# A change to a kernel

A Trainium2 kernel in Tile. Each change is traced through the code before it is run; then its result is given, and at the end why.

## The inputs

From the reference program:

~~~python
D_MODEL = 1024
BATCH = 1
SEQ = 256
DEPTH = 1
CHUNK = 64
N_META = 16
HEAD_DIM = 64
Q_BLOCK = 128
POOL_WINDOWS = (2, 4, 8, 16)
N_POOL_GROUPS = 4
POOL_WIDTH = D_MODEL // 4
POOL_GROUP = POOL_WIDTH // N_POOL_GROUPS
FOX_HEADS = (3 * D_MODEL // 8) // HEAD_DIM
FOX_WIDTH = FOX_HEADS * HEAD_DIM
SB_HEADS = (3 * D_MODEL // 8) // HEAD_DIM
SB_WIDTH = SB_HEADS * HEAD_DIM
MIX_WIDTH = POOL_WIDTH + FOX_WIDTH + SB_WIDTH
IN_WIDTH = POOL_WIDTH + 3 * FOX_WIDTH + FOX_HEADS + 3 * SB_WIDTH
IN_SPLITS = (
    POOL_WIDTH,
    POOL_WIDTH + FOX_WIDTH,
    POOL_WIDTH + 2 * FOX_WIDTH,
    POOL_WIDTH + 3 * FOX_WIDTH,
    POOL_WIDTH + 3 * FOX_WIDTH + FOX_HEADS,
    POOL_WIDTH + 3 * FOX_WIDTH + FOX_HEADS + SB_WIDTH,
    POOL_WIDTH + 3 * FOX_WIDTH + FOX_HEADS + 2 * SB_WIDTH,
)
D_FF = ((8 * D_MODEL // 3 + 255) // 256) * 256
EPS = 1e-6
MIX_WIDTH_2 = D_MODEL
CONV_WIDTH = MIX_WIDTH_2 // 2
CONV_GROUPS = 8
CONV_K = 3
MLSTM_HEADS = 4
CHUNK_2 = 128
def setup_inputs(seed=0):
    out = dict(first_inputs(seed))
    for name, value in second_inputs(seed + 1).items():
        if name != "x":
            out[name + "_2"] = value
    return out
def setup_inputs(seed=0):
    import zlib
    import numpy as np
    out = dict(_drawn_inputs(seed))
    spreads = {}
    factors = {'conv_b_2': 5.061, 'gate_i_bias_2': 8.0, 'mlstm_norm_2': 3.255, 'norm_ffn2_post_2': 3.669}
    for name, (base, spread) in spreads.items():
        noise = np.random.default_rng([zlib.crc32(name.encode()), seed]).standard_normal(out[name].shape)
        drawn = base * np.exp(spread * noise) if base else spread * noise
        out[name] = __import__('jax').numpy.asarray(drawn.astype(out[name].dtype))
    for name, factor in factors.items():
        out[name] = (out[name] * factor).astype(out[name].dtype)
    return out
~~~

## The kernel

This version passes the check below. Parts that the changes do not touch are left out, as marked.

~~~python
from contextlib import ExitStack
import numpy as np
import concourse.bass as bass
import concourse.tile as tile
from concourse import mybir
from concourse._compat import with_exitstack
F32 = mybir.dt.float32
F32R = mybir.dt.float32r
AF = mybir.ActivationFunctionType
ALU = mybir.AluOpType
AX = mybir.AxisListType
PSUM = bass.MemoryType.PSUM
D = 1024
NM = 16
S = 256
T = NM + S
FF = 2816
# ... lines 18 to 20 left out
_C = {}
def _consts():
    p = np.arange(128)[:, None]
    cols = []
    def add(name, a):
        full = np.zeros((128, a.shape[1]), np.float32)
        full[: a.shape[0]] = a
        at = sum(c.shape[1] for c in cols)
        _C[name] = (at, a.shape[1])
        cols.append(full)
# ... lines 31 to 55 left out
    add("nsel2", sel)
    j = np.arange(-128, 256)[None, :]
    add("le", (j <= p))
    x = np.arange(128)[None, :]
    z = np.zeros((128, 128))
    add("mge", np.concatenate([z + NEG, np.where(x >= p, 0.0, NEG), z], 1))
    add("mle", np.concatenate([z, np.where(x <= p, 0.0, NEG), z + NEG], 1))
# ... lines 63 to 68 stand in the diff
        self.extra, self.turn = None, 0
    def put(self, name, ap):
        if name in self.dbg:
            self.nc.sync.dma_start(self.dbg[name], ap)
    def bank(self, name):
        return self.ps.tile([128, 512], F32, tag="b", name=name)
    def c(self, name, rows=128, lo=0, n=None):
        at, w = _C[name]
# ... lines 77 to 86 stand in the diff
        else:
            self.nc.vector.scalar_tensor_tensor(out, src, scale, hi.bitcast(F32), op0=ALU.mult, op1=ALU.subtract)
    def mm3(self, out, l, r, start, stop, skip=False):
        (lh, ll), (rh, rl) = l, r
        mm = self.nc.tensor.matmul
        mm(out, lh, rh, start=start, stop=False, skip_group_check=skip)
        mm(out, lh, rl, start=False, stop=False, skip_group_check=skip)
        mm(out, ll, rh, start=False, stop=stop, skip_group_check=skip)
    def unit(self, srcs, K, C, later=None):
        per = min(K, 1024 // C)
        subs = []
        for k0 in range(0, K, per):
            n = per * C
            raw = self.wraw.tile([128, 1024], F32, tag="raw", name="raw")
            rv = raw[:, :n].rearrange("p (k c) -> p k c", k=per)
            for c0, c1, src in srcs:
                self.nc.sync.dma_start(rv[:, :, c0:c1], src[:, k0 : k0 + per, :])
            sub = self.wsub
            if self.extra is not None:
                self.turn = (self.turn + 1) % 16
# ... lines 107 to 113 stand in the diff
                later.append(split)
            subs.append((h, l))
        def get(k):
            h, l = subs[k // per]
            o = (k % per) * C
            return h[:, o : o + C], l[:, o : o + C]
        return get
    def narrow(self, pool, src, C):
        raw = pool.tile([128, 8, C], F32, name="nraw")
        self.nc.sync.dma_start(raw, src)
        h = pool.tile([128, 8, C], F32R, name="nh")
        l = pool.tile([128, 8, C], F32R, name="nl")
        self.hi(h, raw)
        self.lo(l, raw, h)
        return lambda k: (h[:, k, :], l[:, k, :])
    def rows(self, w, k0, K, c0, C):
        return w[k0 * 128 : (k0 + K) * 128, c0 : c0 + C].rearrange("(k p) c -> p k c", p=128)
    def gain(self, v):
        t = self.gpool.tile([128, D], F32, tag="gain", name="gain")
        self.nc.gpsimd.dma_start(t, v.to_broadcast([128, D]))
        return t
    def rstd(self, ss, n=1):
        nc = self.nc
        ms = self.small.tile([128, n], F32, tag=f"ms{n}", name="ms")
        nc.vector.tensor_scalar(ms, ss, 1.0 / D, EPS, op0=ALU.mult, op1=ALU.add)
        r = self.small.tile([128, n], F32, tag=f"rs{n}", name="rs")
        nc.gpsimd.tensor_tensor(r, ms, self.mhalf[:, 0:1], op=ALU.pow)
# ... lines 141 to 147 stand in the diff
        if len(parts) == 2:
            self.nc.vector.tensor_tensor(ss[:, 0:1], ss[:, 0:1], ss[:, 1:2], op=ALU.add)
        return ss[:, 0:1]
    def to_T(self, src, at, n=128):
        nc = self.nc
        per = 8 if n < 64 else 4
        for k0 in range(0, 8, per):
            tp = self.bank("tp").rearrange("p (k n) -> p k n", k=per)[:, :, :n]
            for k in range(per):
                nc.tensor.transpose(tp[:, k, :], src[:n, (k0 + k) * 128 : (k0 + k + 1) * 128], self.c("ident", n, 0, n))
            dst = self.xh[:, k0 : k0 + per, at : at + n]
            self.hi(dst, tp)
            self.lo(self.xl[:, k0 : k0 + per, at : at + n], tp, dst)
    def x(self, k, half):
        o = NM + 128 * half
        return self.xh[:, k, o : o + 128], self.xl[:, k, o : o + 128]
    def setup(self):
        nc, tc, ctx = self.nc, self.tc, self.ctx
        pool = lambda name, bufs, **k: ctx.enter_context(tc.tile_pool(name=name, bufs=bufs, **k))
        self.ps = pool("ps", 8, space=PSUM)
        self.cp = pool("cp", 1)
        self.small = pool("small", 4)
        self.gpool = pool("gp", 2)
        self.wraw = pool("wraw", 4)
        self.wsub = pool("wsub", 6)
        self.res = pool("res", 1)
        self.xh = self.cp.tile([128, 8, T], F32R, name="xh")
        self.xl = self.cp.tile([128, 8, T], F32R, name="xl")
        self.work = pool("work", 2)
        self.const = self.cp.tile([128, _RAT], F32, name="const")
        self.mhalf = self.cp.tile([128, 1], F32, name="mhalf")
        nc.vector.memset(self.mhalf, -0.5)
        nc.scalar.preload_act_table_set("natural_log_exp_and_others")
        self.epst = self.cp.tile([128, 1], F32, name="epst")
        nc.vector.memset(self.epst, EPS)
        self.onet = self.cp.tile([128, 1], F32, name="onet")
        nc.vector.memset(self.onet, 1.0)
# ... lines 185 to 197 stand in the diff
        for v in ("pool_scale", "fox_out_gain", "sb_out_gain", "conv_b_2", "conv_w_2"):
            src = r128(a[v]) if v != "conv_w_2" else a[v].rearrange("o j (t p) -> (o j t) p", p=128)
            n = src.shape[0]
            nc.sync.dma_start(vr[at : at + n, :], src)
            setattr(self, "at_" + v, at)
            at += n
        tp = self.bank("tpv")
        nc.tensor.transpose(tp[:, :24], vr, self.c("ident", 24, 0, 24))
        self.vec = self.cp.tile([128, 24], F32, name="vec")
# ... lines 207 to 210 left out
    def logsig(self, pool, z, shape, tag):
        nc = self.nc
        t = pool.tile(shape, F32, tag=tag, name=tag + "t")
        nc.scalar.activation(t, z, AF.Abs)
        nc.scalar.activation(t, t, AF.Exp, scale=-1.0)
        nc.scalar.activation(t, t, AF.Ln, bias=self.onet[: shape[0]])
# ... lines 217 to 223 stand in the diff
            pool = lambda name, bufs=1: mix.enter_context(tc.tile_pool(name=name, bufs=bufs))
            bp = pool("b1")
            bw = pool("b1w", 2)
            mm = lambda *a_, **k_: nc.tensor.matmul(*a_, skip_group_check=True, **k_)
            meta = self.gpool.tile([128, D], F32, tag="gain", name="meta")[:NM]
            g1 = self.gpool.tile([128, D], F32, tag="gain", name="gain")
            nc.sync.dma_start(xs[0], a["x"][0:128, :])
            nc.scalar.dma_start(meta, a["meta_tokens"])
            nc.sync.dma_start(g1, a["norm1"].to_broadcast([128, D]))
            nc.scalar.dma_start(self.const[:, :128], a["const"][:, :128])
            nc.sync.dma_start(xs[1], a["x"][128:256, :])
            win = a["w_in"]
            splits = []
            wpool = self.unit([(0, 256, self.rows(win, 0, 8, 0, 256))], 8, 256, splits)
            with tc.manual_schedule(engines={mybir.EngineType.Activation, mybir.EngineType.DVE}):
# ... lines 239 to 266 stand in the diff
                for k in range(8):
                    wh, wl = get(k)
                    self.mm3(ps[:m, : T - n0], (wh[:, c0 : c0 + m], wl[:, c0 : c0 + m]),
                             (xh[:, k, n0:], xl[:, k, n0:]), k == 0, k == 7)
                return ps[:m, : T - n0]
            def wu(c0, C):
                return self.unit([(0, C, self.rows(win, 0, 8, c0, C))], 8, C)
            def split2(name, ps, m, n, scale=1.0, bufs=1):
                h = bp.tile([m, n], F32R, tag=name + "h", name=name + "h", bufs=bufs)
                l = bp.tile([m, n], F32R, tag=name + "l", name=name + "l", bufs=bufs)
                self.hi(h, ps, scale)
                self.lo(l, ps, h, None if scale == 1.0 else scale)
                return h, l
            yh = bp.tile([128, 8, S], F32R, name="y1h")
            yl = bp.tile([128, 8, S], F32R, name="y1l")
            def qkv(c0):
                for i in range(5):
                    C = 256 if i < 4 else 128
                    get = wu(c0 + 256 * i, C)
                    for j in range(C // 128):
                        t = 2 * i + j
                        ps = proj(get, 128 * j, 128, NM if t < 3 else 0)
# ... lines 289 to 292 left out
                        else:
                            v = bp.tile([128, T], F32, tag="vT", name="vT", bufs=4)
# ... lines 295 to 297 left out
            for t in range(2):
                for p in range(2):
                    pair = []
                    for x in "hl":
                        v = bp.tile([128, 192], F32R, name=f"vp{x}{t}{p}")
                        nc.gpsimd.memset(v.bitcast(F32), 0.0)
                        pair.append(v)
                    vpad[t, p] = pair
            def zeroed(nm):
                pair = []
                for x in "hl":
                    t = bp.tile([128, 512], F32R, name=nm + x)
                    nc.gpsimd.memset(t[:, 0:128].bitcast(F32), 0.0)
                    pair.append(t)
# ... lines 312 to 314 left out
            def vpads(vT, nm, p, joint):
                tiles = []
                tp = self.bank("tpv")
                for t in range(2):
                    nc.tensor.transpose(tp[:, 128 * t : 128 * t + 128], vT[:, NM + 128 * t : NM + 128 * (t + 1)], self.c("ident"))
# ... lines 320 to 323 left out
                nc.gpsimd.tensor_copy(vm[0:64, o : o + 16], vT[0:64, 0:NM])
                nc.gpsimd.tensor_copy(vm[64:128, o + 16 : o + 32], vT[64:128, 0:NM])
                nc.tensor.transpose(tp[:w, 256:384], vm, self.c("ident"))
                for t in range(2):
                    vh, vl = vpad[t, p % 2]
                    src = tp[:, 128 * t : 128 * t + 128].rearrange("p (i c) -> p i c", i=2)
                    dst = lambda x: x.rearrange("p (i c) -> p i c", c=64)[:, 0::2, :]
                    self.hi(dst(vh), src)
                    self.lo(dst(vl), src, dst(vh))
                    tiles.append((vh, vl))
                return tiles, split2(f"vmT{p}", tp[:w, 256:384], w, 128)
            def av(o, i, vt, pth, ptl, first):
                for t in (1, 0):
                    vh, vl = vt[t]
                    sl = slice(0, 256) if t else slice(256, 512)
                    self.mm3(o, (vh[:, 64 * i : 64 * i + 128], vl[:, 64 * i : 64 * i + 128]),
                             (pth[:, sl], ptl[:, sl]), first and t == 1, False, True)
            def headnorm1(o):
                sq = bw.tile([128, S], F32, tag="sq", name="sq")
                nc.scalar.activation(sq, o, AF.Square)
                return sq
            def headnorm2(o, sq, gain, k):
# ... lines 346 to 349 left out
                nc.scalar.activation(r, r, AF.Exp, scale=-0.5)
                y = bw.tile([128, S], F32, tag="sq", name="y")
                nc.vector.scalar_tensor_tensor(y, o, gain, r, op0=ALU.mult, op1=ALU.mult)
                self.hi(yh[:, k, :], y)
                self.lo(yl[:, k, :], y, yh[:, k, :])
            pw = bp.tile([128, 2, 128], F32, name="pw")
# ... lines 356 to 360 left out
            def pool_u(t):
# ... lines 362 to 366 left out
                for step in range(2 + 2 * t):
# ... lines 368 to 372 left out
                    if step >= 2 * t:
                        q = slice(0, 64) if step == 2 * t else slice(64, 128)
                        nc.vector.scalar_tensor_tensor(d[q], cur[q, NM:], 1.0 / w, u[q, NM:], op0=ALU.mult, op1=ALU.subtract)
                U[t] = d
            def pool_w(t):
                ps = self.bank("pl")
                nc.tensor.matmul(ps[:, :S], pw[:, t, :], U[t], start=True, stop=True)
                sc = self.col("pool_scale", t)
                nc.scalar.activation(yh[:, t, :], ps[:, :S], AF.Copy, scale=sc)
# ... lines 382 to 388 stand in the diff
            z = bw.tile([6, T], F32, tag="hr", name="flz")
            nc.vector.tensor_scalar(z, fl, fb, None, op0=ALU.add)
            lf = self.logsig(bw, z, [6, T], "P21")
            fox, sb = [], []
            ftiles = qkv(256)
            fox.append(next(ftiles))
            self.constants()
            pool_weights()
            for _ in range(2):
                fox.append(next(ftiles))
            lts = []
            lt = bp.tile([128, 3, 2, 128], F32R, tag="ltkm", name="lt")
            nc.gpsimd.memset(lt.bitcast(F32), 0.0)
            for i, (t0, n) in enumerate(((0, NM), (NM, 128), (NM + 128, 128))):
# ... lines 403 to 405 left out
                src = tp[:n, None, :6].to_broadcast([n, 4, 6])
                self.hi(pair[0][:n, :, 0:6], src)
                self.lo(pair[1][:n, :, 0:6], src, pair[0][:n, :, 0:6])
                lts.append((pair, n, t0))
            for _ in range(2):
                fox.append(next(ftiles))
# ... lines 412 to 416 left out
            C = bp.tile([102, T], F32R, name="C")
            self.hi(C, cps[:102, :T])
            for j in (32, 96):
                self.lo(C[j : j + 6], cps[j : j + 6, :T], C[j : j + 6])
# ... lines 421 to 424 left out
            def f_scores(h):
# ... lines 426 to 432 left out
                sl = slice(64 * i, 64 * i + 64)
                for half in range(2):
# ... lines 435 to 437 left out
                    self.mm3(sp[:, :T], (qh[sl, qs], ql[sl, qs]), (kh[sl], kl[sl]), True, False)
# ... lines 439 to 442 left out
                    nc.vector.tensor_tensor_reduce(s_[:, :w], sp[:, :w], self.c("causal", 128, T - w, w), 1.0, -3e38,
                                                   op0=ALU.add, op1=ALU.max, accum_out=mx)
                    nc.vector.tensor_scalar(mx, mx, -1.0, None, op0=ALU.mult)
                    sm = self.small.tile([128, 1], F32, tag="sm", name="sm")
                    nc.scalar.activation(s_[:, :w], s_[:, :w], AF.Exp, bias=mx, accum_out=sm)
                    nc.vector.reciprocal(sm, sm)
                    nc.vector.tensor_scalar(P2[half][:, i, :], s_[:, NM:w], sm, None, op0=ALU.mult)
                    nc.vector.tensor_scalar(PM[half][:, i, :], s_[:, :NM], sm, None, op0=ALU.mult)
            def f_transpose(h):
# ... lines 452 to 458 left out
                self.hi(pth[:, 128:512], tp[:, :384])
                self.lo(ptl[:, 128:512], tp[:, :384], pth[:, 128:512])
                if i:
# ... lines 462 to 464 left out
                    pmh = bw.tile([32, S], F32R, tag="pmh", name="pmh", bufs=1)
                    pml = bw.tile([32, S], F32R, tag="pml", name="pml", bufs=1)
                    self.hi(pmh, tp[:32, :S])
                    self.lo(pml, tp[:32, :S], pmh)
# ... lines 469 to 482 left out
            T_ = lambda: sb.append(next(stiles))
# ... lines 484 to 514 left out
            km2 = bp.tile([128, 2, 3, 96], F32R, tag="ltkm", name="km")
            nc.gpsimd.memset(km2.bitcast(F32), 0.0)
            for x in range(2):
                km = km2[:, x]
                for p in range(3):
                    for i in range(2):
                        sl = slice(64 * i, 64 * i + 64)
                        at = 16 * (2 * p + i)
                        nc.gpsimd.tensor_copy(km[sl, p, at : at + 16], sb[3 + p][x][sl, 0:NM].bitcast(F32))
                kms.append(km)
            G = {}
            def softplus(z, m, n, tag):
                t = bw.tile([m, n], F32, tag=tag, name="spl")
                nc.scalar.activation(t, z, AF.Abs)
                nc.scalar.activation(t, t, AF.Exp, scale=-1.0)
# ... lines 530 to 532 left out
            def s_meta():
# ... lines 534 to 537 left out
                h_ = bp.tile([96, S], F32R, tag="sMh", name="sMh")
                l_ = bp.tile([96, S], F32R, tag="sMl", name="sMl")
                self.hi(h_, s_)
                self.lo(l_, s_, h_)
# ... lines 542 to 545 left out
            def s_scores(h):
                p, i = divmod(h, 2)
                (qh, ql), (kh, kl) = sb[p], sb[3 + p]
                sl = slice(64 * i, 64 * i + 64)
                z = self.bank("sz")
                for t in (1, 0):
                    zz = z[:, 0:256] if t else z[:, 256:512]
                    ks = slice(NM + 128 * t, NM + 128 * t + 128)
                    self.mm3(zz, (kh[sl, ks], kl[sl, ks]), (qh[sl], ql[sl]), t == 1, False, True)
# ... lines 555 to 561 left out
                self.lo(sl_[:, 128:512], s_, sh[:, 128:512])
            def s_later(h):
# ... lines 564 to 576 left out
                self.lo(al[:, 128:512], e, ah[:, 128:512])
# ... lines 578 to 582 left out
            def s_metaexp():
                e = bw.tile([96, S], F32, tag="hr", name="eM")
                nc.scalar.activation(e, G["zM"], AF.Exp)
                h_ = bp.tile([96, S], F32R, tag="sMh", name="eMh")
                l_ = bp.tile([96, S], F32R, tag="sMl", name="eMl")
                self.hi(h_, e)
                self.lo(l_, e, h_)
# ... lines 590 to 612 left out
            for p in range(3):
                s_norm(p)
            self.put("yh", yh.bitcast(F32))
            self.put("yl", yl.bitcast(F32))
            acc = self.outproj(a["w_out"], yh, yl, range(8))
            for half in range(2):
# ... lines 619 to 625 stand in the diff
        def part(half, i):
            if not 0 <= i < 8:
                return
            k = order[i]
            if half == 0:
                got[i] = self.unit([(0, D, self.rows(w, k, 1, 0, D))], 1, D)
            wh, wl = got[i](0)
            hs = slice(128 * half, 128 * half + 128)
            for n in range(2):
                sl = slice(512 * n, 512 * n + 512)
                self.mm3(acc[half][n], (yh[:, k, hs], yl[:, k, hs]), (wh[:, sl], wl[:, sl]), i == 0, i == 7)
        for i in range(8 + LAG):
# ... lines 638 to 644 stand in the diff
        if True:
            gus, dns, ps, gs, gT, acc, rstd = {}, {}, {}, {}, {}, [None, None], [None, None]
            def load_gu(c):
                if c < NCH:
                    gus[c] = self.unit([(0, 256, self.rows(wg, 0, 8, 256 * c, 256)),
                                        (256, 512, self.rows(wu, 0, 8, up0 + 256 * c, 256))], 8, 512)
            def load_dn(c):
                if 0 <= c < NCH:
                    dns[c] = self.unit([(0, D, self.rows(wd, 2 * c, 2, 0, D))], 2, D)
            def gate_up(half, c, part):
                if not 0 <= c < NCH:
                    return
                if part == 0:
                    ps[half] = self.bank("gu")
                b = ps[half]
                for k in range(4 * part, 4 * part + 4):
                    self.mm3(b, self.x(k, half), gus[c](k), k == 0, k == 7)
                if part == 0:
                    return
                sg = fp.tile([128, 256], F32, tag="sg", name="sg")
                nc.scalar.activation(sg, b[:, 0:256], AF.Silu, scale=rstd[half])
                g = fp.tile([128, 256], F32, tag="g", name="g")
                nc.vector.scalar_tensor_tensor(g, b[:, 256:512], rstd[half], sg, op0=ALU.mult, op1=ALU.mult)
                gs[half] = g
            def transpose(half, c):
                if not 0 <= c < NCH:
                    return
                tp = self.bank("gtp")
                for j in range(2):
                    nc.tensor.transpose(tp[:, 128 * j : 128 * j + 128], gs[half][:, 128 * j : 128 * j + 128], self.c("ident"))
                gh = fp.tile([128, 256], F32R, tag="gh", name="gh")
                gl = fp.tile([128, 256], F32R, tag="gl", name="gl")
                self.hi(gh, tp[:, :256])
                self.lo(gl, tp[:, :256], gh)
                gT[half] = gh, gl
            def down(half, c):
                if not 0 <= c < NCH:
                    return
                if c == 0:
                    acc[half] = [self.bank("acc") for _ in range(2)]
                gh, gl = gT[half]
                for j in range(2):
                    wh, wl = dns[c](j)
                    js = slice(128 * j, 128 * j + 128)
                    for n in range(2):
                        sl = slice(512 * n, 512 * n + 512)
# ... lines 691 to 733 stand in the diff
        if scale != 1.0:
            nc.vector.tensor_scalar(r, r, scale, None, op0=ALU.mult)
        t = self.work.tile([128, D], F32, tag="xn", name="pt")
        for n in range(2):
# ... lines 738 to 744 stand in the diff
        with mix:
# ... lines 746 to 752 stand in the diff
            nc.gpsimd.dma_start(gb[:, 8:16], a["gate_f_bias_2"].to_broadcast([128, 8]))
            hg = bp.tile([128, 512], F32, name="hg")
            nc.gpsimd.dma_start(hg, a["mlstm_norm_2"].to_broadcast([128, 512]))
            z = bp.tile([128, 2, 16], F32, name="gz")
            sgo = [bp.tile([128, 512], F32, name=f"sgo{h}") for h in range(2)]
            vx = [bp.tile([128, 4, 129], F32, name=f"vx{h}") for h in range(2)]
            def tokmajor(ps, get, C, half, ks=range(8)):
                for k in ks:
                    self.mm3(ps[:, :C], self.x(k, half), get(k), k == 0, k == 7)
            def gates(half):
                ps = self.bank("tg")
                tokmajor(ps, gg, 16, half)
                nc.vector.tensor_tensor(z[:, half, :], ps[:, :16], gb, op=ALU.add)
            def values(half):
                ps = self.bank("tv")
                tokmajor(ps, gv, 512, half)
                nc.gpsimd.memset(vx[half][:, :, 128:129], 1.0)
                nc.scalar.copy(vx[half][:, :, 0:128], ps.rearrange("p (h c) -> p h c", h=4))
            def outgate(half, ps):
                nc.scalar.activation(sgo[half], ps, AF.Sigmoid)
# ... lines 773 to 791 stand in the diff
                for k in range(8):
                    wh, wl = get(k)
                    self.mm3(ps[:, :S], (wh[:, c0 : c0 + 128], wl[:, c0 : c0 + 128]),
                             (self.xh[:, k, NM:], self.xl[:, k, NM:]), k == 0, k == 7)
                return ps[:, :S]
            lf = self.logsig(bw, z[:, :, 8:16], [128, 2, 8], "lf")
            lw = [bp.tile([128, 2, 2, 36], F32R, name=f"lw{i}") for i in range(2)]
            liw = bp.tile([128, 2, 36], F32, name="liw")
# ... lines 800 to 802 left out
            for d in range(2):
                cs = slice(32 * d, 32 * d + 4)
                src = lf[:, :, 4 * d : 4 * d + 4]
                self.hi(lw[0][:, :, d, cs], src)
                self.lo(lw[1][:, :, d, cs], src, lw[0][:, :, d, cs])
                nc.vector.tensor_copy(liw[:, :, cs], z[:, :, 4 * d : 4 * d + 4])
            qk = []
            R = bp.tile([128, S], F32, name="R")
            MU = bp.tile([128, S], F32R, name="MU")
            rt = bp.tile([128, 2, 100], F32, name="rt")
            def qk_tiles(u):
                get = self.unit([(0, 256, self.rows(w, 0, 8, 1536 + 256 * u, 256))], 8, 256)
                for j in range(2):
                    ps = featmajor(get, 128 * j)
                    h = bp.tile([128, S], F32R, name=f"qk{u}{j}h")
                    l = bp.tile([128, S], F32R, name=f"qk{u}{j}l")
                    self.hi(h, ps, 1.0 if u else 0.125)
                    self.lo(l, ps, h, None if u else 0.125)
                    qk.append((h, l))
            def gate_rows():
# ... lines 823 to 833 left out
                bT = bp.tile([36, S], F32, name="bT")
# ... lines 835 to 837 left out
                mus = [bp.tile([36, S], F32, name=f"mu{i}") for i in range(2)]
# ... lines 839 to 851 left out
                nc.scalar.activation(R[64:100], R[64:100], AF.Exp, scale=-1.0)
                nc.gpsimd.memset(MU.bitcast(F32), 0.0)
                self.hi(MU[0:36], mu)
                self.lo(MU[64:100], mu, MU[0:36])
# ... lines 856 to 860 left out
            hsum = [bp.tile([128, 4, 128], F32, name=f"hs{i}") for i in range(2)]
            M = {}
            def m_scores(h):
                p, sl = h // 2, slice(64 * (h % 2), 64 * (h % 2) + 64)
                (qh, ql), (kh, kl) = qk[p], qk[2 + p]
                sc = self.bank("sc")
                for c in range(2):
                    ks = slice(128 * c, 128 * c + 128)
                    self.mm3(sc[:, 256 * c : 256 * c + 256], (kh[sl, ks], kl[sl, ks]), (qh[sl], ql[sl]), c == 0, c == 1)
                ss = bw.tile([128, 512], F32, tag="ss", name="ssc")
                nc.scalar.copy(ss, sc)
                for d in range(2):
                    e = self.bank("pe")
                    for c in range(2):
                        ec = e[:, 256 * c : 256 * c + 256]
                        mm(ec, self.c("nsel2", 100, 4 * d + h, 1).to_broadcast([100, 128]), MU[0:100], start=c == 0, stop=False)
# ... lines 877 to 879 left out
                    for c in range(2):
# ... lines 881 to 886 left out
                        nc.vector.tensor_tensor(pt_[:, r0:r1], pt_[:, r0:r1], ss[:, r0:r1], op=ALU.mult)
                    M[h, d] = pt_
            def m_av(h):
                for c in range(2):
# ... lines 891 to 905 left out
                    nc.scalar.activation(hf, nd[:, 0:128], AF.Copy, scale=dn[:, 0:1])
                    nc.vector.scalar_tensor_tensor(hsum[c][:, h, :], nd[:, 256:384], dn[:, 1:2], hf, op0=ALU.mult, op1=ALU.add)
            yh = bp.tile([128, 8, S], F32R, name="y2h")
            yl = bp.tile([128, 8, S], F32R, name="y2l")
            Y = {}
            def m_norm():
                for c in range(2):
                    s4 = self.small.tile([128, 4], F32, tag="s4", name="s4")
                    for h in range(4):
                        nc.scalar.activation(bw.tile([128, 128], F32, tag="hf", name="junk"), hsum[c][:, h, :], AF.Square, accum_out=s4[:, h : h + 1])
                    nc.vector.tensor_scalar(s4, s4, 1.0 / 128, EPS, op0=ALU.mult, op1=ALU.add)
# ... lines 917 to 919 left out
                    for h in range(4):
                        hs_ = slice(128 * h, 128 * h + 128)
                        nc.vector.scalar_tensor_tensor(ym[:, hs_], hsum[c][:, h, :], r4[:, h : h + 1], sgo[c][:, hs_], op0=ALU.mult, op1=ALU.mult)
                    Y[c] = ym
            def m_out():
                for c in range(2):
# ... lines 926 to 929 left out
                    self.hi(yh[:, 4:8, dst], tp)
                    self.lo(yl[:, 4:8, dst], tp, yh[:, 4:8, dst])
            def conv():
                for u in range(2):
                    cs, ys = [], []
                    for part, c0 in enumerate((512, 1024, 0)):
                        get = self.unit([(0, 256, self.rows(w, 0, 8, c0 + 256 * u, 256))], 8, 256)
                        for j in range(2):
                            t = 2 * u + j
                            ps = featmajor(get, 128 * j)
                            if part == 0:
                                c = bw.tile([128, S], F32, tag=f"cg{j}", name="cg")
                                nc.scalar.copy(c, ps)
                                cs.append(c)
                            elif part == 1:
                                up = bw.tile([128, S + 2], F32, tag="cu", name="cu")
                                nc.gpsimd.memset(up[:, 0:1], 0.0)
                                nc.gpsimd.memset(up[:, S + 1 : S + 2], 0.0)
                                nc.vector.tensor_tensor(up[:, 1 : S + 1], ps, cs[j], op=ALU.mult)
                                y = bw.tile([128, S], F32, tag=f"cy{j}", name="cy")
                                nc.vector.tensor_scalar(y, up[:, 0:S], self.col("conv_w_2", t), self.col("conv_b_2", t), op0=ALU.mult, op1=ALU.add)
                                for x in (1, 2):
                                    nc.vector.scalar_tensor_tensor(y, up[:, x : x + S], self.col("conv_w_2", 4 * x + t), y, op0=ALU.mult, op1=ALU.add)
                                ys.append(y)
                            else:
                                y = ys[j]
                                nc.vector.tensor_tensor(y, y, ps, op=ALU.mult)
                                self.hi(yh[:, t, :], y)
                                self.lo(yl[:, t, :], y, yh[:, t, :])
# ... lines 959 to 963 left out
            for _ in range(3):
# ... lines 965 to 981 left out
            for _ in cv:
                pass
            m_out()
            self.put("y2h", yh.bitcast(F32))
            self.put("y2l", yl.bitcast(F32))
            acc = self.outproj(a["w_mix_out_2"], yh, yl, (4, 5, 6, 7, 0, 1, 2, 3))
# ... lines 988 to 993 stand in the diff
        xs = []
# ... lines 995 to 1043 stand in the diff
        Kern(ctx, tc, a, out, dbg).run()
_INS = [
    "x", "meta_tokens", "norm1", "w_in", "forget_bias", "pool_w", "pool_scale", "fox_out_gain", "sb_out_gain",
    "w_out", "norm2", "w_gate", "w_up", "w_down", "final_norm", "norm_ffn1_pre_2", "norm_ffn1_post_2",
    "w_ffn1_in_2", "w_ffn1_out_2", "norm_mix_pre_2", "norm_mix_post_2", "w_mix_in_2", "conv_w_2", "conv_b_2",
    "gate_i_bias_2", "gate_f_bias_2", "mlstm_norm_2", "w_mix_out_2", "norm_ffn2_pre_2", "norm_ffn2_post_2",
    "w_ffn2_in_2", "w_ffn2_out_2",
]
_KEEP = ("conv_w_2", "norm1")
def _aps(nc, inputs):
    arrays, args = {}, {}
    for name in _INS + ["const"]:
        v = _CONST if name == "const" else np.ascontiguousarray(inputs[name])
        arrays[f"in_{name}_dram"] = v
        ap = nc.dram_tensor(f"in_{name}_dram", v.shape, mybir.dt.from_np(v.dtype), kind="ExternalInput").ap()
        if name == "final_norm":
            ap = ap.rearrange("(o n) -> o n", o=1)
        elif len(v.shape) >= 3 and name != "conv_w_2":
# ... lines 1062 to 1064 left out
def kernel(**inputs):
# ... lines 1066 to 1069 left out
    out = nc.dram_tensor("out_0_dram", (1, S, D), F32, kind="ExternalOutput").ap()
# ... lines 1071 to 1074 left out
~~~

## The check

Each version is built for the chip and then run in the instruction-level simulator with its race detector on. The run must end, and the outputs must be finite and agree with the reference within bounds. A version can fail by a data race, a semaphore race, a deadlock, NaN or inf, wrong values, a read of memory that it has not written, or a refusal by the build. The simulator fills memory that was never written with NaN and refuses most reads of bytes that still belong to an earlier tile. Tile gives a tile its slot at its first write; tiles of one tag take their slots in the order in which the code first writes them, while other ready work may be reordered; a deadlock over slots is found when the kernel is built.

## Change 1, to the kernel above

~~~diff
--- before.py
+++ after.py
@@ -63,6 +63,7 @@
     return np.concatenate(cols, 1).astype(np.float32)
 _CONST = _consts()
 _RAT = _C["identr"][0]
+_MAT = _C["nsel2"][0]
 class Kern:
     def __init__(self, ctx, tc, a, out, dbg=None, stop=None):
         self.ctx, self.tc, self.nc, self.a, self.out, self.dbg = ctx, tc, tc.nc, a, out, dbg or {}
@@ -77,10 +78,18 @@
         n = w if n is None else n
         if at < _RAT:
             return self.const[:rows, at + lo : at + lo + n]
-        at -= _RAT
-        return self.constr[:rows, at + lo : at + lo + n]
+        t, at = (self.constr, at - _RAT) if at < _MAT else (self.constm, at - _MAT)
+        return t[:rows, at + lo : at + lo + n]
+    def constants_r(self, pool, name, c0, c1):
+        t = pool.tile([128, c1 - c0], F32R, name=name)
+        for i in range(c0, c1, 1024):
+            w = min(1024, c1 - i)
+            tmp = self.wraw.tile([128, 1024], F32, tag="raw", name="ctmp")
+            self.nc.sync.dma_start(tmp[:, :w], self.a["const"][:, i : i + w])
+            self.nc.vector.tensor_copy(t[:, i - c0 : i - c0 + w], tmp[:, :w])
+        return t
     def hi(self, out, src, scale=1.0):
-        self.nc.scalar.activation(out, src, AF.Copy, scale=scale)
+        return self.nc.scalar.activation(out, src, AF.Copy, scale=scale)
     def lo(self, out, src, hi, scale=None):
         if scale is None:
             self.nc.vector.tensor_tensor(out, src, hi.bitcast(F32), op=ALU.subtract)
@@ -107,7 +116,7 @@
                 sub = self.wsub if self.turn in (0, 3, 6, 8, 11, 13) else self.extra
             h = sub.tile([128, 1024], F32R, tag="wh", name="wh")
             l = sub.tile([128, 1024], F32R, tag="wl", name="wl")
-            split = lambda h=h[:, :n], l=l[:, :n], raw=raw[:, :n]: (self.hi(h, raw), self.lo(l, raw, h))
+            split = lambda h=h[:, :n], l=l[:, :n], raw=raw[:, :n]: (self.hi(h, raw), self.lo(l, raw, h))[0]
             if later is None:
                 split()
             else:
@@ -141,7 +150,7 @@
         return r
     def sumsq(self, parts):
         ss = self.small.tile([128, 2], F32, tag="ss", name="ss")
-        junk = self.work.tile([128, D], F32, tag="xn", name="junk")
+        junk = self.work.tile([128, D], mybir.dt.bfloat16, tag="junk", name="junk", bufs=1)
         for i, src in enumerate(parts):
             w = src.shape[1]
             self.nc.scalar.activation(junk[:, w * i : w * i + w], src, AF.Square, accum_out=ss[:, i : i + 1])
@@ -185,13 +194,7 @@
     def constants(self):
         nc, a = self.nc, self.a
         nc.sync.dma_start(self.const[:, 128:], a["const"][:, 128:_RAT])
-        c1 = _CONST.shape[1]
-        self.constr = self.cp.tile([128, c1 - _RAT], F32R, name="constr")
-        for i in range(_RAT, c1, 1024):
-            w = min(1024, c1 - i)
-            tmp = self.wraw.tile([128, 1024], F32, tag="raw", name="ctmp")
-            nc.sync.dma_start(tmp[:, :w], a["const"][:, i : i + w])
-            nc.vector.tensor_copy(self.constr[:, i - _RAT : i - _RAT + w], tmp[:, :w])
+        self.constr = self.constants_r(self.cp, "constr", _RAT, _MAT)
         vr = self.cp.tile([24, 128], F32, name="vr")
         r128 = lambda v: v.rearrange("o (t p) -> (o t) p", p=128)
         at = 0
@@ -217,7 +220,7 @@
         r = pool.tile(shape, F32, tag=tag, name=tag + "r")
         nc.vector.scalar_tensor_tensor(r, z, 0.0, t, op0=ALU.min, op1=ALU.subtract)
         return r
-    def block1_mix(self, xs):
+    def block1_mix(self, xs, done):
         nc, tc, a = self.nc, self.tc, self.a
         mix = ExitStack()
         with mix:
@@ -239,28 +242,30 @@
                 todo = {}
                 def stats(i, src, n):
                     ss = self.small.tile([128, 1], F32, tag="ss1", name="ss")
-                    xn = self.work.tile([128, D], F32, tag="xn", name="xn1")
-                    nc.scalar.activation(xn[:n], src, AF.Square, accum_out=ss[:n])
+                    junk = self.wraw.tile([128, D], F32, tag="raw", name="junk")
+                    nc.scalar.activation(junk[:n], src, AF.Square, accum_out=ss[:n])
                     nc.vector.tensor_scalar(ss[:n], ss[:n], 1.0 / D, EPS, op0=ALU.mult, op1=ALU.add)
                     r = self.small.tile([128, 1], F32, tag="rs1", name="rs")
                     nc.gpsimd.tensor_tensor(r[:n], ss[:n], self.mhalf[:n], op=ALU.pow)
-                    todo[i] = src, n, r, xn
+                    todo[i] = src, n, r
                 def scaled(i):
-                    src, n, r, xn = todo[i]
+                    src, n, r = todo[i]
+                    xn = self.work.tile([128, D], F32, tag="xn", name="xn1")
                     for j in range(2):
                         sl = slice(512 * j, 512 * j + 512)
                         nc.vector.scalar_tensor_tensor(xn[:n, sl], src[:, sl], r[:n], g1[:n, sl], op0=ALU.mult, op1=ALU.mult)
+                    return xn
                 stats(0, xs[0], 128)
                 stats(2, meta, NM)
-                scaled(0)
-                scaled(2)
-                self.to_T(todo[0][3], NM)
-                self.to_T(todo[2][3], 0, NM)
+                x0 = scaled(0)
+                xm = scaled(2)
                 stats(1, xs[1], 128)
-                scaled(1)
+                self.to_T(x0, NM)
+                self.to_T(xm, 0, NM)
+                x1 = scaled(1)
                 splits[0]()
-                self.to_T(todo[1][3], NM + 128)
-                splits[1]()
+                self.to_T(x1, NM + 128)
+                tail = splits[1]()
             xh, xl = self.xh, self.xl
             def proj(get, c0, m, n0):
                 ps = self.bank("pj")
@@ -382,7 +387,8 @@
                 nc.vector.scalar_tensor_tensor(yl[:, t, :], ps[:, :S], sc, yh[:, t, :].bitcast(F32), op0=ALU.mult, op1=ALU.subtract)
             pool_u(0)
             pool_u(1)
-            gl = self.narrow(bp, self.rows(win, 0, 8, 1408, 6), 6)
+            with tc.issue_after(tail.ins):
+                gl = self.narrow(bp, self.rows(win, 0, 8, 1408, 6), 6)
             fl = proj(gl, 0, 6, 0)
             fb = bp.tile([6, 1], F32, name="fb")
             nc.sync.dma_start(fb, a["forget_bias"].rearrange("o h -> h o"))
@@ -619,7 +625,7 @@
                 for n in range(2):
                     sl = slice(512 * n, 512 * n + 512)
                     nc.vector.tensor_tensor(xs[half][:, sl], xs[half][:, sl], acc[half][n], op=ALU.add)
-        return xs
+                done(half)
     def outproj(self, w, yh, yl, order):
         acc = [[self.bank("acc") for _ in range(2)] for _ in range(2)]
         got = {}
@@ -638,7 +644,7 @@
             part(0, i)
             part(1, i - LAG)
         return acc
-    def ffn(self, pre, wg, wu, wd, up0, done):
+    def ffn(self, xn, wg, wu, wd, up0, done):
         nc, tc = self.nc, self.tc
         NCH = FF // 256
         fp = self.fp
@@ -691,43 +697,53 @@
                         self.mm3(acc[half][n], (gh[:, js], gl[:, js]), (wh[:, sl], wl[:, sl]), c == 0 and j == 0, c == NCH - 1 and j == 1)
                 if c == NCH - 1:
                     done(half, acc[half])
-            rstd[0] = pre(0)
-            for c in range(NCH + 1):
+            def pre(half):
+                t, rstd[half] = xn[half]
+                self.to_T(t, NM + 128 * half)
+            pre(0)
+            L = NCH - 1
+            for c in range(NCH):
                 load_gu(c)
                 gate_up(0, c, 0)
                 load_dn(c - 1)
-                if c < NCH:
-                    transpose(0, c - 1)
-                    gate_up(0, c, 1)
-                    down(0, c - 1)
-                else:
-                    transpose(0, c - 1)
+                transpose(0, c - 1)
+                gate_up(0, c, 1)
+                down(0, c - 1)
                 if c == 1:
-                    rstd[1] = pre(1)
-                gate_up(1, c - 1, 0)
-                if c == NCH:
-                    down(0, c - 1)
-                transpose(1, c - 2)
-                gate_up(1, c - 1, 1)
-                down(1, c - 2)
-            transpose(1, NCH - 1)
-            down(1, NCH - 1)
-    def gained(self, h, g, half):
+                    pre(1)
+                if c < L:
+                    gate_up(1, c - 1, 0)
+                    transpose(1, c - 2)
+                    gate_up(1, c - 1, 1)
+                    down(1, c - 2)
+            load_dn(L)
+            gate_up(1, L - 1, 0)
+            transpose(1, L - 2)
+            transpose(0, L)
+            gate_up(1, L - 1, 1)
+            down(1, L - 2)
+            down(0, L)
+            gate_up(1, L, 0)
+            transpose(1, L - 1)
+            gate_up(1, L, 1)
+            down(1, L - 1)
+            transpose(1, L)
+            down(1, L)
+    def gained(self, h, g):
         nc = self.nc
         xn = self.work.tile([128, D], F32, tag="xn", name="xn")
         for j in range(2):
             sl = slice(512 * j, 512 * j + 512)
             nc.vector.tensor_tensor(xn[:, sl], h[:, sl], g[:, sl], op=ALU.mult)
-        self.to_T(xn, NM + 128 * half)
-        return self.rstd(self.sumsq([h]))
-    def normed(self, h, g, half):
+        return xn, self.rstd(self.sumsq([h]))
+    def normed(self, h, g):
         nc = self.nc
         r = self.rstd(self.sumsq([h]))
         xn = self.work.tile([128, D], F32, tag="xn", name="xn")
         for j in range(2):
             sl = slice(512 * j, 512 * j + 512)
             nc.vector.scalar_tensor_tensor(xn[:, sl], h[:, sl], r, g[:, sl], op0=ALU.mult, op1=ALU.mult)
-        self.to_T(xn, NM + 128 * half)
+        return xn
     def post(self, x, banks, g, scale):
         nc = self.nc
         r = self.rstd(self.sumsq(banks))
@@ -738,7 +754,7 @@
             sl = slice(512 * n, 512 * n + 512)
             nc.vector.scalar_tensor_tensor(t[:, sl], banks[n], r, g[:, sl], op0=ALU.mult, op1=ALU.mult)
             nc.vector.tensor_tensor(x[:, sl], x[:, sl], t[:, sl], op=ALU.add)
-    def mixer2(self, xs):
+    def mixer2(self, xs, xn, done):
         nc, tc, a = self.nc, self.tc, self.a
         mix = ExitStack()
         mm = nc.tensor.matmul
@@ -746,7 +762,6 @@
             pool = lambda name, bufs=1: mix.enter_context(tc.tile_pool(name=name, bufs=bufs))
             bp = pool("b2")
             bw = pool("b2w", 2)
-            gm = self.gain(a["norm_mix_pre_2"])
             w = a["w_mix_in_2"]
             gb = bp.tile([128, 16], F32, name="gb")
             nc.gpsimd.dma_start(gb[:, 0:8], a["gate_i_bias_2"].to_broadcast([128, 8]))
@@ -773,19 +788,19 @@
                 nc.gpsimd.tensor_tensor(sgo[half], sgo[half], hg, op=ALU.mult)
             gg = self.narrow(bp, self.rows(w, 0, 8, 3072, 16), 16)
             gv = self.unit([(0, 512, self.rows(w, 0, 8, 2048, 512))], 8, 512)
-            self.normed(xs[0], gm, 0)
+            self.to_T(xn[0], NM)
             values(0)
-            self.normed(xs[1], gm, 1)
+            self.constm = self.constants_r(bp, "constm", _MAT, _CONST.shape[1])
             go = self.unit([(0, 512, self.rows(w, 0, 8, 2560, 512))], 8, 512)
             po = [self.bank("to") for _ in range(2)]
-            tokmajor(po[0], go, 512, 0, range(4))
+            tokmajor(po[0], go, 512, 0)
+            outgate(0, po[0])
+            gates(0)
+            self.to_T(xn[1], NM + 128)
             values(1)
-            tokmajor(po[0], go, 512, 0, range(4, 8))
-            outgate(0, po[0])
             tokmajor(po[1], go, 512, 1)
             outgate(1, po[1])
             tc.keep_in_program_order(nc.scalar.preload_act_table_set("natural_log_exp_and_others"))
-            gates(0)
             gates(1)
             def featmajor(get, c0):
                 ps = self.bank("fm")
@@ -988,6 +1003,7 @@
             g = self.gain(a["norm_mix_post_2"])
             for half in range(2):
                 self.post(xs[half], acc[half], g, 1.0)
+                done(half)
     def run(self):
         nc, a, tc = self.nc, self.a, self.tc
         self.setup()
@@ -995,49 +1011,52 @@
         for half in range(2):
             x = self.res.tile([128, D], F32, name=f"x{half}")
             xs.append(x)
-        self.block1_mix(xs)
-        for half in range(2):
-            self.put(f"h1_{half}", xs[half])
-        g2 = self.gain(a["norm2"])
-        gf = []
+        xn, gain = {}, {}
         ffn = ExitStack()
+        def named(name):
+            if name not in gain:
+                gain[name] = self.gain(a[name])
+            return gain[name]
         def open_ffn():
             self.fp = ffn.enter_context(tc.tile_pool(name="ffn", bufs=2))
             self.extra = ffn.enter_context(tc.tile_pool(name="wsub2", bufs=9))
         def close_ffn():
             self.extra = None
             ffn.close()
-        open_ffn()
-        def done(half, banks):
+        def after_mix1(half):
+            self.put(f"h1_{half}", xs[half])
+            xn[half] = self.gained(xs[half], named("norm2"))
+        def after_ffn(half, banks):
             x = xs[half]
-            if not gf:
-                gf.append(self.gain(a["final_norm"]))
             for n in range(2):
                 sl = slice(512 * n, 512 * n + 512)
                 nc.vector.tensor_tensor(x[:, sl], x[:, sl], banks[n], op=ALU.add)
             r = self.rstd(self.sumsq([x]))
             for n in range(2):
                 sl = slice(512 * n, 512 * n + 512)
-                nc.vector.scalar_tensor_tensor(x[:, sl], x[:, sl], r, gf[0][:, sl], op0=ALU.mult, op1=ALU.mult)
+                nc.vector.scalar_tensor_tensor(x[:, sl], x[:, sl], r, named("final_norm")[:, sl], op0=ALU.mult, op1=ALU.mult)
             self.put(f"h2_{half}", x)
-        self.ffn(lambda half: self.gained(xs[half], g2, half), a["w_gate"], a["w_up"], a["w_down"], 0, done)
-        for n in (1, 2):
-            g = self.gain(a[f"norm_ffn{n}_pre_2"])
-            gp = []
-            def done(half, banks):
-                if not gp:
-                    gp.append(self.gain(a[f"norm_ffn{n}_post_2"]))
-                self.post(xs[half], banks, gp[0], 0.5)
-                self.put(f"h{2 * n + 1}_{half}", xs[half])
-                if n == 2:
-                    nc.sync.dma_start(self.out[128 * half : 128 * half + 128, :], xs[half])
-            self.ffn(lambda half: self.gained(xs[half], g, half), a[f"w_ffn{n}_in_2"], a[f"w_ffn{n}_in_2"], a[f"w_ffn{n}_out_2"], FF, done)
-            close_ffn()
-            if n == 1:
-                self.mixer2(xs)
-                open_ffn()
-                for half in range(2):
-                    self.put(f"h4_{half}", xs[half])
+            xn[half] = self.gained(x, named("norm_ffn1_pre_2"))
+        def after_ffn1(half, banks):
+            self.post(xs[half], banks, named("norm_ffn1_post_2"), 0.5)
+            self.put(f"h3_{half}", xs[half])
+            xn[half] = self.normed(xs[half], named("norm_mix_pre_2"))
+        def after_mix2(half):
+            self.put(f"h4_{half}", xs[half])
+            xn[half] = self.gained(xs[half], named("norm_ffn2_pre_2"))
+        def after_ffn2(half, banks):
+            self.post(xs[half], banks, named("norm_ffn2_post_2"), 0.5)
+            self.put(f"h5_{half}", xs[half])
+            nc.sync.dma_start(self.out[128 * half : 128 * half + 128, :], xs[half])
+        self.block1_mix(xs, after_mix1)
+        open_ffn()
+        self.ffn(xn, a["w_gate"], a["w_up"], a["w_down"], 0, after_ffn)
+        self.ffn(xn, a["w_ffn1_in_2"], a["w_ffn1_in_2"], a["w_ffn1_out_2"], FF, after_ffn1)
+        close_ffn()
+        self.mixer2(xs, xn, after_mix2)
+        open_ffn()
+        self.ffn(xn, a["w_ffn2_in_2"], a["w_ffn2_in_2"], a["w_ffn2_out_2"], FF, after_ffn2)
+        close_ffn()
 @with_exitstack
 def tile_two_blocks(ctx: ExitStack, tc: tile.TileContext, a, out, dbg=None):
     with tc.manual_schedule(engines={mybir.EngineType.PE}):
~~~

### Trace

1. Hunks in order.
- `_MAT` added; `c()` splits the F32R constants into `constr` [_RAT,_MAT) and `constm` [_MAT,end); `constants_r` loads through tag "raw".
- `hi` and the split lambda return the ACT instruction.
- `sumsq`: junk moves from tag "xn" to tag "junk", bf16, bufs=1.
- `block1_mix`: stats junk moves to "raw" (4 slots); `xn1` is made in `scaled`; `narrow` sits under `issue_after(tail.ins)`; `done(half)` is called after the residual add.
- `ffn`: takes `xn`; the tail is unrolled by hand.
- `gained`/`normed` return the "xn" tile (work, 2 slots); `to_T` moves to the consumer.
- `mixer2`: `gm` removed, `constm` loaded in `bp`, projections reordered.
- `run`: callbacks, gains through `named` (tag "gain", 2 slots).

2. Constants. `nsel2`, `le`, `mge`, `mle` and any later names now resolve to `self.constm`, first assigned in `mixer2` after `values(0)`. Is one read earlier? Printed block 1 code reads `ident` and `causal`. `causal` is added in lines 31 to 55, before `nsel2`, so its offset is below `_MAT`. The printed read of `nsel2` is in `m_scores`, after the load and inside `with mix`. The other constant reads of block 1 are left out.

3. Opening, "raw" slots. `wpool` is `unit(..., 8, 256, splits)`: per = 4, two raw tiles A and B, held until `splits[0]`, `splits[1]`. Three junks follow: J0, J2, J1. Slots: A, B, J0, J2; J1 needs a release. J0 has a single accessor, its own Square, earlier on ACT, so the slot frees with no dependence on later work. Raw loads of later units are written after J1 by tag order. `[128, D]` F32 equals the 4 KiB slot size.

4. Opening, "xn". x0 and xm take both slots. `scaled(1)` on DVE needs the x0 slot, freed by the transposes of `to_T(x0, NM)`, traced before it and dependent only on `scaled(0)` and `ident`. Second-bank `lo` ops of that `to_T` precede `scaled(1)` on DVE. No cycle forms. `narrow` after `tail` is an ordering edge on ACT to an earlier instruction; `tail` is the return of `hi`.

5. `sumsq` junk. ACT Square writes bf16 to SBUF, offsets 0 and 512 elements, with an fp32 `accum_out`. The Trainium skill, "ScalarE activation tables: per-element evaluation and per-set limits", states that the accumulator adds the fp32 results, so the sum does not depend on the junk dtype. The junk is never read; each new junk waits for the prior Square on the same engine. Growth is 2 KiB per partition, against `constm` leaving `cp` for `bp`. A total cannot be formed.

6. "xn" after mix 1. `after_mix1(0)` writes G0, `after_mix1(1)` writes G1; the opening tiles are long read. In `ffn`, `pre(0)` reads G0 at the start and `pre(1)` reads G1 at c = 1. `to_T` overwrites `xh` columns 16..143 after all mix-1 projections in program order, and Tile tracks that overwrite.

7. First FFN to second. `down(0, 10)` calls `after_ffn(0)`, which writes G0' to the free slot but does not touch `xh`. `gate_up(1, 10, ·)` reads `x(k, 1)`, columns 144..271, still the old half 1. `after_ffn(1)` writes G1'. Two live tiles, two slots; both read in the next `ffn`. The `rstd` tiles (tag "rs1", 4 slots): order r0, rstd0', r1, rstd1', while old rstd[1] is last read in `gate_up(1,10,1)`. At rstd0' the live set is old rstd1, r0, rstd0': three. In the next FFN two are held and `post`/`normed` make short-lived ones: at most four.

8. `after_ffn1`, the tightest case. `post(0)` writes t (slot a) and its DVE add reads it. `normed(0)` writes N0 (slot b), held to `mixer2`. `post(1)` writes t' to slot a, released by the DVE add of half 0. `normed(1)` writes N1 to slot a after the add of half 1, directly before on DVE. Does anything need a third slot while N0, N1 are held? `sumsq` no longer uses the tag. In `mixer2`, `to_T(xn[0], NM)` and `to_T(xn[1], NM + 128)` free both before `post`. `after_mix2` repeats the pattern: t, G0, t', G1.

9. "gain" slots. `norm2` is written after meta and g1, read early. In `after_ffn(0)`: `final_norm` then `norm_ffn1_pre_2`, two slots; `norm2` was last read in `after_mix1(1)`. Both are read again in `after_ffn(1)`, cached by `named`. `after_ffn1(0)`: post and `norm_mix_pre_2`, two slots, predecessors finished in the earlier FFN. `mixer2`: `norm_mix_post_2` plus `norm_ffn2_pre_2`; finally `norm_ffn2_post_2`. Never three at once. The DMAs sit on the GpSimd queue next to the `pow` ops; each waits on reads traced earlier.

10. FFN tail, NCH = 11, L = 10. In-loop c = 0: `gate_up(1,-1)` and `transpose(1,-2)` return at once. c = 1: `pre(1)` precedes `gate_up(1,0,0)`. c = 9: half 1 has gate_up to 8, down to 7. c = 10: half 0 gate_up 10, down 9; `dns[9]` loaded. Tail: `gate_up(1,9,0)`; `transpose(1,8)` reads gs[1] = g(1,8), not yet replaced; `transpose(0,10)` reads g(0,10); `gate_up(1,9,1)`; `down(1,8)` uses gT[1] of chunk 8; `down(0,10)`; then chunks 9 and 10 of half 1 in the same pattern. Every chunk is covered once, start at c = 0, stop at c = 10.

11. Tail slots. Tag "g" (2): g(1,8), g(0,10) are both read before g(1,9). Tags "gh"/"gl" (2): gT(1,8), gT(0,10) are consumed by `down(1,8)`, `down(0,10)` before gT(1,9). PSUM: 4 acc, one gu, two gtp: 7 of 8. Weights, 15 subs: at `load_dn(10)` live are gus[9], gus[10] (4 each) and dns[8], [9], [10] (2 each): 14. The old code held 12 there, but 14 in-loop at `load_dn(c-1)`: gus[c-1], gus[c], dns[c-3..c-1]. Does the split into pools of 6 and 9 fit? The 14 are consecutive allocations except that dns[8] is followed by gus[9]... order: gus9, dns8, gus10, dns9, dns10, consecutive. Turns 0,3,6,8,11,13 go to `wsub`; the 14 live drop two adjacent turns, at most one of them `wsub` and at least one `extra`: at most 6 and at most 9. It fits. The in-loop count of the old code includes dns[c-3] ahead of gus[c-1], also 14 consecutive.

12. `mixer2`. `gv` holds 4 subs until `values(1)`; `go` needs 4; `wsub` has 6 with `extra` None. PE order: `values(0)`, `tokmajor(po[0], go, 512, 0)` over k = 0..7, then `values(1)`. per = 2, so go subs cover k pairs: go0, go1 take slots 5, 6; go2 (k = 4,5) needs a slot held by a `gv` sub. Those are released only by `values(1)`, or go0 by `tokmajor(po[1])`, both later on PE, which runs under `manual_schedule(engines={PE})`. The old code closed this with `range(4)`, then `values(1)`, then `range(4, 8)`; that split is removed. `close_ffn()` sets `self.extra = None` before `mixer2`, so all 8 subs draw on `pool("wsub", 6)`. The matmul at k = 4 waits for `hi` into go2, which waits for a slot, which waits for matmuls queued behind it: a cycle.

13. Weighing. Steps 2 to 11 close on printed lines, apart from unseen constant reads and the SBUF total of step 5. Step 12 gives eight live "wh"/"wl" tiles over six slots under fixed PE order, on every schedule. The forecast is a slot deadlock found at build.

Verdict before the run: it deadlocks (chance of passing: 4 in 100).

### Result

The version deadlocked.

~~~text
DeadlockException: Deadlock detected!
Tile wh_5173 (needed by I-5175, InstActivation from kernel.py::92) is waiting for a slot of tag 'wh' (without tag= or offset=, a tile's tag is its name) of pool 'wsub' (bufs=6); all of that tag's slots are held by wh_5089, wh_5095, wh_5101, wh_5107, wh_5161, wh_5167.
Tile cu_6060 (needed by I-6061, InstMemset from kernel.py::961) is waiting for a slot of tag 'cu' (without tag= or offset=, a tile's tag is its name) of pool 'b2w' (bufs=2); all of that tag's slots are held by cu_5656, cu_5693.
Tile raw_5483 (needed by I-5484, InstDMACopy from kernel.py::112) is waiting for a slot of tag 'raw' (without tag= or offset=, a tile's tag is its name) of pool 'wraw' (bufs=4); all of that tag's slots are held by raw_5171, raw_5177, raw_5356, raw_5362.
Tile gain_7910 (needed by I-7911, InstDMACopy from kernel.py::142) is waiting for a slot of tag 'gain' (without tag= or offset=, a tile's tag is its name) of pool 'gp' (bufs=2); all of that tag's slots are held by gain_6389, gain_6405.
If the tiles on a line above must be live at the same time, raise bufs= for their tag or give some of them another tag.
  line 1090, in kernel: with tile.TileContext(nc) as tc:
~~~

## Trying a fix

Step 12 found this fault. `wh_5173`, written by `hi` at line 92, is go2; its six `wsub` holders are the four `gv` tiles `wh_5089` to `wh_5107` plus go0 and go1, `wh_5161` and `wh_5167`. The repair must put `values(1)` before k = 4.

~~~diff
--- before.py
+++ after.py
@@ -794,9 +794,10 @@
             go = self.unit([(0, 512, self.rows(w, 0, 8, 2560, 512))], 8, 512)
             po = [self.bank("to") for _ in range(2)]
-            tokmajor(po[0], go, 512, 0)
-            outgate(0, po[0])
+            tokmajor(po[0], go, 512, 0, range(4))
             gates(0)
             self.to_T(xn[1], NM + 128)
             values(1)
+            tokmajor(po[0], go, 512, 0, range(4, 8))
+            outgate(0, po[0])
             tokmajor(po[1], go, 512, 1)
             outgate(1, po[1])
~~~

With k = 0 to 3 the PE needs only four `gv` tiles and two `go` tiles, six in all; `values(1)` then frees four for go2 and go3. `po[0]` stays open across `gates(0)`, `to_T` and `values(1)`, at most a few of eight banks. The `raw`, `cu` and `gain` lines look like consequences. What remains is a hidden fault or the unseen SBUF total with `constm` in `bp`, which weighs moderately. Chance of passing: 86 in 100.

The patched version passed the check.

The run confirms that the reordered projection removes the cycle and that `constm` fits in `bp`; the patched version was not run on a chip. The patch cures the fault. It gives up finishing `po[0]` and `outgate(0, po[0])` before `values(1)`, a part of the change. "The repair must put `values(1)` before k = 4" is too strong: the message also offers a larger `bufs=`, untried here. The printed code shows no second place to mend.

## Why change 1 failed

The rule comes from the message and the code: under a fixed PE order, a matmul can run only if its weight tiles get slots without waiting for a reader queued behind it. Before the change, `range(4)`, then `values(1)`, then `range(4, 8)` protected these lines: the last reader of `gv` ran before the third `go` sub was needed.

On a chip. The build stops while the instructions are being ordered, so no program exists and nothing reaches a chip.

The trace in hindsight. The forecast was right, and step 12 decided it.

Step 11 has two false counts. "The old code held 12 there": at the old `load_dn(10)` only gus[10], dns[9] and dns[10] were live, 8 subs. "14 in-loop ... dns[c-3..c-1]", repeated at the step's end: `down(1, c-3)` has already run in the previous trip, so the count is 12. The new tail count of 14 and its fit into 6 + 9 are right. Step 7 also overcounts: rstd0' is computed from the `x` that the last readers of r0 write, so r0 is no longer live there and the live set is two, not three. In step 8 the add of half 1 does not stand directly before the write of N1 on DVE: the `tensor_scalar` of `rstd` lies between them, and the slot count is not affected.

Step 2 rested on left-out constant reads. The patched version differs from the failing one only in the `mixer2` ordering, so its pass settles that doubt and the SBUF total that step 5 left open. It also shows that the slots of steps 3 to 11 suffice for the build and the simulator.

To carry over. When matmuls are reordered or a split k-loop is merged under a fixed PE order, take each matmul in turn. For each tag it reads, count the tiles first written up to the last one it needs, less those whose last reader stands before it, and compare the count, pool by pool, with the `bufs` that the tag has in the pools open at that point. Tiles that are allocated in the code but first written after the last one it needs do not count yet.
